# A change to a kernel

A Trainium2 kernel in raw Bass. Each change is traced through the code before it is run; then its result is given, and at the end why.

## The inputs

From the reference program:

~~~python
D_MODEL = 2048
BATCH = 1
SEQ = 256
DEPTH = 2
N_MIXERS = 2
N_LAYERS_A = (DEPTH + 1) // 2
N_LAYERS_B = DEPTH // 2
DSA_PATTERNS = ((128, 1), (512, 4), (2048, 16))
DSA_GROUPS = len(DSA_PATTERNS)
DSA_HEADS = 16
DSA_HEAD_DIM = 128
DSA_WIDTH = DSA_HEADS * DSA_HEAD_DIM
DSA_BLOCK = 128
DSA_IN = 3 * DSA_GROUPS * DSA_WIDTH + DSA_WIDTH
MLA_HEADS = 16
MLA_Q_RANK = 512
MLA_KV_RANK = 512
MLA_NOPE = 128
MLA_ROPE = 64
MLA_V = 128
MLA_WIDTH = MLA_HEADS * MLA_V
MLA_IN = MLA_Q_RANK + MLA_KV_RANK + MLA_ROPE + MLA_WIDTH
MLA_QBLOCK = 128
ROPE_THETA = 10000.0
RMS_EPS = 1e-6
LN_EPS = 1e-5
DEEPNORM_ALPHA = (2 * DEPTH) ** 0.25
DEEPNORM_BETA = (8 * DEPTH) ** -0.25
D_MIX = D_MODEL
GLA_W = D_MIX // 4
GDN_W = D_MIX // 4
DIFF_W = D_MIX // 2
GLA_HEADS = 4
GLA_DV = GLA_W // GLA_HEADS
GLA_DK = GLA_DV // 2
GLA_RANK = 16
GLA_TAU = 16.0
GDN_HEADS = 4
GDN_D = GDN_W // GDN_HEADS
CONV_K = 4
DIFF_HEADS = 4
DIFF_DV = DIFF_W // DIFF_HEADS
DIFF_D = DIFF_DV // 2
CHUNK = 64
def setup_inputs(seed=0):
    out = dict(first_inputs(seed))
    for name, value in second_inputs(seed + 1).items():
        if name != "x":
            out[name + "_2"] = value
    return out
def setup_inputs(seed=0):
    import zlib
    import numpy as np
    out = dict(_drawn_inputs(seed))
    spreads = {}
    factors = {'mla_q_norm': 8.0,
     'mla_kv_norm': 8.0,
     'ln_g': 3.44,
     'norm_w_2': 3.26,
     'b_ada_2': 3.564,
     'gla_b_lr_2': 8.0,
     'gla_norm_w_2': 8.0,
     'gdn_norm_w_2': 6.493,
     'diff_q_norm_w_2': 8.0,
     'diff_k_norm_w_2': 8.0,
     'diff_norm_w_2': 7.683}
    for name, (base, spread) in spreads.items():
        noise = np.random.default_rng([zlib.crc32(name.encode()), seed]).standard_normal(out[name].shape)
        drawn = base * np.exp(spread * noise) if base else spread * noise
        out[name] = __import__('jax').numpy.asarray(drawn.astype(out[name].dtype))
    for name, factor in factors.items():
        out[name] = (out[name] * factor).astype(out[name].dtype)
    return out
~~~

## The kernel

This version passes the check below. Parts that the changes do not touch are left out, as marked.

~~~python
from contextlib import ExitStack
import concourse.bass as bass
import numpy as np
from concourse import mybir
F32 = mybir.dt.float32
F32R = mybir.dt.float32r
I32 = mybir.dt.int32
ALU = mybir.AluOpType
ACT = mybir.ActivationFunctionType
AX_X = mybir.AxisListType.X
P = 128
D = 2048
KT = D // P
T = 2
BW = 512
# ... lines 16 to 73 left out
def spare(c):
    for s, n0 in enumerate(SEAMS):
        if c - n0 in (-2, -1, 2, 3):
            return s, (c - n0) % 2
    return None
def lag(c):
    for n0 in SEAMS:
        if c - n0 in (-2, -1):
            return None
        if 0 <= c - n0 < 6:
            return 8 if n0 == EXACT else 4
    return 2
def chunk_at(c0, h):
    return c0 + (h - FIRST) // 2
def block_at(b):
    return (FIRST, NARROW)[b] if b < 2 else 8 * b
AT_DQ, AT_GATES, AT_DECAY, AT_CONV, AT_NATURAL = 14, 17, 17, 16, (21, 29, 37)
AT_GDN = (38, 62)
# ... lines 92 to 98 stand in the diff
K_ID, K_INV, K_MASK, K_TRI, K_TAIL, K_CH2, K_LEV, K_CHI, K_COL, K_LOW, K_UP, K_END = np.cumsum(
    [0, 128, 64 + 32 + 64 + 2, 4 * 384, 128, 128, 256, 6 * 128, 4, 256, 128, 128]).tolist()
def constants():
    i = np.arange(P)
    c = np.zeros((P, K_END), np.float32)
    c[:, K_ID:K_ID + 128] = np.eye(P)
    for g, (win, dil) in enumerate(((128, 1), (512, 4), (2048, 16), (256, 1))):
# ... lines 106 to 121 left out
    for k in range(6):
        pair = (i[:, None] >> (k + 1)) == (i[None, :] >> (k + 1))
        low = ((i[:, None] >> k) & 1 == 1) & ((i[None, :] >> k) & 1 == 0)
        c[:, K_LEV + k * 128:K_LEV + (k + 1) * 128] = pair & low
# ... lines 126 to 133 left out
class Side:
# ... lines 135 to 137 left out
    def upto(self, slot):
        while self.due is not None and self.due <= slot:
# ... lines 140 to 147 left out
    def sync(self):
        self.eng.wait_ge(self.sem, self.n)
def bcast(ap, n, axis):
    shape = list(ap.shape)
    shape.insert(axis, n)
    return ap.unsqueeze(axis).broadcast_to(shape)
def program(nc, io, out):
    with ExitStack() as ctx:
        def sb(name, cols, dt=F32):
            return ctx.enter_context(nc.sbuf_tensor(name, [P, cols], dt))
        def sem(name):
            return ctx.enter_context(nc.semaphore(name))
        CST = sb("constants", K_END)
        IDENT = CST[:, K_ID:K_ID + 128]
# ... lines 162 to 164 left out
        X = sb("x", T * D)[:, :].rearrange("p (t d) -> p t d", t=T)
        with nc.sbuf_tensor("y_weights", [P, T * D], F32R) as y_weights:
            YW = y_weights
# ... lines 168 to 180 left out
        with nc.sbuf_tensor("arena_weights", [P, ARENA], F32R) as arena_weights:
            ARW = arena_weights
        AR = sb("arena", ARENA)
        spot = [0]
        def take(cols, at=None):
# ... lines 186 to 196 left out
        TP = [ctx.enter_context(nc.psum_tensor(f"turn{a}", [P, BW], F32)) for a in range(2)]
        SP = ctx.enter_context(nc.psum_tensor("scores", [P, BW], F32))
        PV = ctx.enter_context(nc.psum_tensor("attended", [P, BW], F32))
# ... lines 200 to 216 left out
        exped = sem("exped")
        p_turned = sem("p_turned")
        pt_copied = sem("pt_copied")
        attended = sem("attended")
        att_read = sem("att_read")
# ... lines 222 to 226 left out
        dve_self, act_self, pool_self, pe_self = sem("dve_self"), sem("act_self"), sem("pool_self"), sem("pe_self")
# ... lines 228 to 240 left out
        def S(name):
            if name not in named:
                named[name] = sem(name)
            return named[name]
        block = ctx.enter_context(nc.Block())
        SM = take(2 * 384, 0).rearrange("p (r n) -> p r n", r=2)
        PR = take(2 * 384).rearrange("p (r n) -> p r n", r=2)
        PTS = take(2 * 384).rearrange("p (r n) -> p r n", r=2)
        STAT = take(512)
        TMP = take(1024)
        HEADS_END = spot[0]
        NM = STAT[:, 0:24].rearrange("p (g h t) -> p g h t", g=3, h=4)
# ... lines 253 to 255 left out
        LS = STAT[:, 48:64].rearrange("p (r h t) -> p r h t", r=2, h=4)
        RL = STAT[:, 64:72].rearrange("p (h t) -> p h t", h=4)
# ... lines 258 to 269 left out
        PROWS = PTS[:, 0, 0:128]
# ... lines 271 to 284 left out
        MPT = TMP[:, 512:1024].rearrange("p (r s) -> p r s", r=2)
# ... lines 286 to 296 left out
        LAM, NLAM, OML, EL = small[:, 504:505], small[:, 505:506], small[:, 506:507], small[:, 507:509]
        HTMP = TMP.rearrange("p (r n) -> p r n", r=2)
        DIAG = take(256, HEADS_END).rearrange("p (t n) -> p t n", t=T)
        def ada_col(l, third, k):
            at = 48 * l + 16 * third + k
            return ADC[:, at:at + 1]
# ... lines 303 to 314 left out
        UZ = [QST, KST]
        WT = quad(HEADS_END - 512)
        ST = [take(256, a).rearrange("p (h n) -> p h n", h=2) for a in (1536, 1792)]
        VNEW = [take(256, 2048).rearrange("p (h n) -> p h n", h=2), GB[:, 0:2, :]]
# ... lines 319 to 343 left out
        OG = take(1024, LAY + 1024).rearrange("p (a n) -> p a n", a=8)
        SQG = ATT
        CT0 = LAY + 12 * 259
        AQ, AK, AV = [[take(1024, at).rearrange("p (t n) -> p t n", t=T) for at in pair]
                      for pair in ((CT0, HEADS_END), (CT0 + 1024, HEADS_END + 1024), (CT0 + 2048, LATE))]
        DQT, DKT = [[x[p].rearrange("p t n -> p (t n)").rearrange("p (h s) -> p h s", h=4) for p in range(2)] for x in (AQ, AK)]
# ... lines 350 to 355 stand in the diff
            if s is None:
                return WH[:, c % 2], WL[:, c % 2]
            pair = [YW[:, a * D:(a + 1) * D] if s[1] else ARW[:, at:at + D] for a, at in enumerate(SPARE_AT[s[0]])]
            return [x.rearrange("p (k n) -> p k n", k=CK) for x in pair]
        @block.sync
        def _(sp):
            def load_x(g):
                cols = slice(g * BW, (g + 1) * BW)
                sp.dma_start(X[:, :, cols], io["x"][0].rearrange("(t p) d -> p t d", p=P)[:, :, cols]).then_inc(x_loaded[g], 16)
# ... lines 365 to 409 left out
            for n, (b, j) in enumerate(OUT_ORDER):
                load(C_DSA_OUT + n, io["dsa_w_out"][0], CK * j, b * BW)
            w = io["mla_w_in"][0]
            for b, (col, n) in enumerate(MLA_IN_COLS):
# ... lines 414 to 420 left out
            for n, (b, j) in enumerate(OUT_ORDER):
                load(C_MLA_OUT + n, io["mla_w_out"][0], CK * j, b * BW)
            for l in range(LAYERS):
                c = C_LAYERS + l * LAYER_CHUNKS
                for b, (col, n) in enumerate(IN_COLS):
# ... lines 426 to 429 left out
                for i, (b, j) in enumerate(OUT_ORDER):
                    load(chunk_at(c, IN_HALVES) + i, io["w_out_2"][l], CK * j, b * BW)
            y = out[0].rearrange("(t p) d -> p t d", p=P)
            for b in range(3):
                cols = slice(b * BW, (b + 1) * BW)
                sp.wait_ge(S("x_block"), X_BLOCKS * (LAYERS - 1) + b + 1)
                sp.dma_start(y[:, :, cols], X[:, :, cols]).then_inc(stored, 16)
# ... lines 437 to 441 left out
        def _(pe):
            mm = nc.tensor.matmul
            pe.sem_inc(half_used, 4)
            pe.sem_inc(p_turned, 2)
            pe.sem_inc(attended, 2)
# ... lines 447 to 558 left out
            def turn_in(g):
                pe.wait_ge(x_loaded[g], 16)
                for t in range(T):
                    pe.wait_ge(turn_lo, 2 * g + t + 1)
                    for q in range(4):
                        kt = 4 * g + q
                        ins = nc.tensor.transpose(TP[t][:, q * P:(q + 1) * P], X[:, t, kt * P:(kt + 1) * P], IDENT)
# ... lines 566 to 568 left out
            def scores(n, par, parts, v=None):
                pe.wait_ge(max_found, n + 1)
                for t in range(T):
                    o = SP[:, 0:128] if t == 0 else SP[:, 128:384]
                    for a, (q, kk) in enumerate(parts):
                        ins = mm(o, q[:, t * P:(t + 1) * P], kk[:, 0:(t + 1) * P], start=a == 0, stop=a == len(parts) - 1)
                ins.then_inc(scored, 1)
            def turn_p(n, par):
                pe.wait_ge(exped, 2 + n + 1)
                pe.wait_ge(pt_copied, n + 1)
                for q in range(3):
                    ins = nc.tensor.transpose(TP[0][:, q * P:(q + 1) * P], PR[:, par, q * P:(q + 1) * P], IDENT)
                ins.then_inc(p_turned, 1)
            def attend(n, par, vals):
                pe.wait_ge(pt_copied, 1 + n + 1)
                pe.wait_ge(att_read, n + 1)
                w = vals(0).shape[-1]
# ... lines 586 to 591 stand in the diff
                pe.wait_ge(max_found, seen + 1)
                for q in range(4):
                    at = 384 + 48 * l + 4 * b + q
                    ins = mm(SP[:, at:at + 1], ACC[:, e % 2, q * P:(q + 1) * P], ONES[:, 0:1], start=True, stop=True,
                             skip_group_check=True)
                ins.then_inc(ada_columned, 1)
            pe.wait_ge(ident_loaded, 16)
            turn_in(0)
            def windows():
# ... lines 601 to 606 left out
                for i in range(DSA_ITERS):
                    for g in range(GROUPS):
                        a, B = 3 * i + g, group_base(i, g)
                        for src, what, at, done in ((QN, 0, Q_TURN, q_turned), (KN, 2, K_TURN, k_turned)):
# ... lines 611 to 618 left out
                            for h in range(4):
                                for t in range(T):
                                    o = (h % 2) * 256 + t * P
                                    ins = nc.tensor.transpose(TP[h // 2][:, o:o + P], src[:, t, h * P:(h + 1) * P], IDENT)
                            ins.then_inc(done, 1)
                            summed(B + at, 4 * a)
                        for k in range(6):
# ... lines 626 to 630 left out
                            if 1 <= k <= 4:
                                turn_p(a * 4 + k - 1, (k - 1) % 2)
                            if k >= 2:
# ... lines 634 to 636 left out
                                attend(a * 4 + h, h % 2, lambda t: VN[:, t, h * P:(h + 1) * P])
# ... lines 638 to 640 left out
            def y_turns():
                last = group_base(DSA_ITERS - 1, 2)
                for g in range(4):
                    for t in range(T):
# ... lines 645 to 648 left out
                        for q in range(4):
                            kt = 4 * g + q
                            ins = nc.tensor.transpose(TP[t if g == 3 else 1][:, q * P:(q + 1) * P], Y[:, t, kt * P:(kt + 1) * P],
                                                      IDENT)
                        ins.then_inc(turned, 1)
            side, turns = Side(windows()), Side(y_turns())
            for h in range(DSA_HALVES):
# ... lines 656 to 660 left out
                if h == 8:
# ... lines 662 to 664 left out
                    nc.tensor.transpose(TP[0][:, 0:P], PROWS, IDENT).then_inc(rows_turned, 1)
# ... lines 666 to 824 left out
            def mixers(l):
# ... lines 826 to 838 left out
                for hp in range(2):
# ... lines 840 to 869 left out
                    for n in range(4):
# ... lines 871 to 876 left out
                        else:
# ... lines 878 to 882 left out
                            for h in range(2):
                                a = 2 * h + t
                                mm(PV[:, a * P:(a + 1) * P], QEZ[cc][:, a, :], old[:, h, :], start=False, stop=False,
# ... lines 886 to 892 left out
                        vals = [UZ[0][:, 2 * h, :] if n == 0 else VNEW[n % 2][:, h, :] for h in range(2)]
                        if n < 3:
                            for h in range(2):
                                ins = mm(SP[:, h * P:(h + 1) * P], KTL[:, 2 * h + t, :], vals[h], start=True, stop=True)
                            ins.then_inc(S("gdn_dstate"), 1)
                        for h in range(2):
                            a = 2 * h + t
                            ins = mm(PV[:, a * P:(a + 1) * P], QK[:, a, :], vals[h], start=n == 0 and h == 0, stop=n == 3,
                                     skip_group_check=True)
                        if hp == 1 and n < 2:
# ... lines 903 to 906 left out
                            tiles(TP[0], lambda o, a: nc.tensor.transpose(
                                o, (GQE, GKE)[n][:, (a % 2) * 256 + (a // 2) * P:(a % 2) * 256 + (a // 2) * P + P], IDENT),
# ... lines 909 to 921 left out
                for n in range(3):
# ... lines 923 to 926 left out
                    for q in range(2):
                        ins = mm((SP, PV, SP)[n][:, q * 256:(q + 1) * 256], KTZ[:, cc, t, q * P:(q + 1) * P],
# ... lines 929 to 944 left out
                for p in range(2):
                    d = 2 * (2 * l + p)
                    for q, x in enumerate((AQ, AK)):
                        yield (AT_DIFF[p], AT_TICKS[p] - 1)[q]
# ... lines 949 to 953 left out
                        else:
                            pe.wait_ge(S("diff_copied"), d + 1)
                        pe.wait_ge(S("diff_roped"), d + q + 1)
                        for h in range(4):
                            for t in range(T):
                                o = (h % 2) * 256 + t * P
# ... lines 960 to 986 stand in the diff
                    pe.wait_ge(S("y_ready"), 2 * l + 1 + g // 3)
                    for t in range(T):
                        pe.wait_ge(turn_lo, 44 + 16 * l + 2 * g + t + 1)
                        for q in range(4):
                            kt = 4 * g + q
                            ins = nc.tensor.transpose(TP[t][:, q * P:(q + 1) * P], Y[:, t, kt * P:(kt + 1) * P], IDENT)
                        ins.then_inc(turned, 1)
            def turn_h(l, i):
# ... lines 995 to 1002 left out
                else:
                    pe.wait_ge(S("h_made"), i + 1)
                    for q in range(4):
                        ins = nc.tensor.transpose(TP[i % 2][:, q * P:(q + 1) * P], HN[:, i % 4, q * P:(q + 1) * P], IDENT)
                ins.then_inc(turned, 1)
            for l in range(LAYERS):
# ... lines 1009 to 1016 left out
                def half(c, b, j, q):
                    par, w = (p0 + b) % 2, c % 2
# ... lines 1019 to 1022 left out
                    for k in (2 * q, 2 * q + 1):
                        kk = CK * j + k
                        first, last = kk == 0, kk == KT - 1
                        if 2 <= b <= 3:
                            for ct in range(4):
                                o = PJ[par][ct // 2][:, (ct % 2) * 256:(ct % 2) * 256 + 256]
                                f = slice(ct * P, (ct + 1) * P)
# ... lines 1030 to 1033 left out
                        else:
                            for t in range(T):
                                o = PJ[par][t][:, :]
                                tok = slice(t * P, (t + 1) * P)
# ... lines 1038 to 1045 left out
                for i, (b, j) in enumerate(OUT_ORDER[:14 if l + 1 == LAYERS else 12]):
# ... lines 1047 to 1056 left out
        def _(act):
            A = nc.scalar.activation
            own = Chain(act, act_self)
            for s, n in ((act_evacuated, 2), (exped, 2), (pt_copied, 1)):
                act.sem_inc(s, n)
            def round_half(c, q, n=BW):
                if c == 0 and q == 0:
# ... lines 1064 to 1071 stand in the diff
                A(hi[:, 2 * q:2 * q + 2, 0:n], RAW[:, c % 4, 2 * q:2 * q + 2, 0:n], ACT.Copy).then_inc(hi_made, 1)
            def round_narrow(c, n):
                act.wait_ge(raw_loaded[c % 4], 16 * (c // 4) + 16)
                act.wait_ge(half_used, 4 + 2 * (c - lag(c)) + 2)
                A(WH[:, c % 2].rearrange("p k n -> p (k n)")[:, 0:KT * n], RAW[:, c % 4].rearrange("p k n -> p (k n)")[:, 0:KT * n],
                  ACT.Copy).then_inc(hi_made, 2)
# ... lines 1078 to 1080 left out
                A(a, a, ACT.Sqrt).then_inc(rt_made, 1)
            def hi_part(i, base, src):
                t, g = PARTS[i]
                A(XTH[:, 4 * g:4 * g + 4, t * P:(t + 1) * P], src.rearrange("p (k s) -> p k s", k=4), ACT.Copy).then_inc(turn_hi, 1)
            def hi_in(g):
                for t in range(T):
# ... lines 1087 to 1095 stand in the diff
                A(PR[:, par, 128:384], SM[:, par, 128:384], ACT.Exp, bias=bias(1), accum_out=sums(1))\
                    .then_inc(exped, 1)
            def copy_pt(n, par):
                act.wait_ge(p_turned, 2 + n + 1)
                act.wait_ge(attended, n + 1)
                A(PTS[:, par, :], TP[0][:, 0:384], ACT.Copy).then_inc(pt_copied, 1)
            def block_done(c):
                act.wait_ge(half_used, 4 + 2 * c + 2)
            def evac(dst, par, t, **kw):
                return A(dst, PJ[par][t][:, 0:dst.shape[-1]], kw.pop("func", ACT.Copy), **kw)
            def windows():
                for i in range(DSA_ITERS):
                    for g in range(GROUPS):
                        a, B = 3 * i + g, group_base(i, g)
                        for dst, at, src, done in ((QT, Q_TURN, q_turned, qt_copied), (KTT, K_TURN, k_turned, kt_copied)):
                            yield B + at
                            act.wait_ge(src, 1 + a + 1)
                            own(A(dst[:, 0:2, :], TP[0][:, :].rearrange("p (h s) -> p h s", h=2), ACT.Copy))
                            A(dst[:, 2:4, :], TP[1][:, :].rearrange("p (h s) -> p h s", h=2), ACT.Copy).then_inc(done, 1)
                        for k in range(5):
                            yield B + TICKS + 2 * k
                            if k >= 1:
                                copy_pt(a * 4 + k - 1, (k - 1) % 2)
                            if k < 4:
                                al = (AL[:, k, :], DM[:, k, :]) if g else None
                                exps(a * 4 + k, k % 2, lambda t: NM[:, g, k, t:t + 1], lambda t: LS[:, min(g, 1), k, t:t + 1], al)
            def y_turns():
                last = group_base(DSA_ITERS - 1, 2)
                for g in range(4):
                    for t in range(T):
                        yield last + Y_TURNS[2 * g + t]
                        act.wait_ge(turned, 8 + 2 * g + t + 1)
                        A(XTH[:, 4 * g:4 * g + 4, t * P:(t + 1) * P],
                          TP[t if g == 3 else 1][:, :].rearrange("p (k s) -> p k s", k=4), ACT.Copy).then_inc(turn_hi, 1)
            def dsa_evac(b):
# ... lines 1131 to 1137 left out
                elif kind % 3 == 2:
                    block_done(4 * b + 3)
                    act.wait_ge(attended, 2 + 4 * (3 * i + kind // 3))
# ... lines 1141 to 1146 left out
            for h in range(DSA_HALVES + 32):
# ... lines 1148 to 1157 left out
                if h == 11:
                    act.wait_ge(rows_turned, 1)
                    A(ADC, TP[0][:, 0:P], ACT.Copy).then_inc(S("ada_rows"), 1)
# ... lines 1161 to 1198 left out
            def heads():
                for g, slot in enumerate(AT_RANKS):
# ... lines 1201 to 1203 left out
                    for t in range(T):
                        act.wait_ge(turned, 24 + 2 * g + t + 1)
                        A(CTH[:, 4 * g:4 * g + 4, t * P:(t + 1) * P], TP[t][:, :].rearrange("p (k s) -> p k s", k=4),
                          ACT.Copy).then_inc(turn_hi, 1)
                    if g == 0:
                        yield AT_KP[1]
                        act.wait_ge(kp_turned, 1)
                        A(KPT[:, :], TP[0][:, 0:256], ACT.Copy).then_inc(kp_copied, 1)
# ... lines 1212 to 1226 left out
            def mla_turns():
                for g in range(4):
                    for t in range(T):
                        yield (76, 77, 78, 79, 81, 82, 98, 98)[2 * g + t]
                        act.wait_ge(turned, 28 + 2 * g + t + 1)
                        A(XTH[:, 4 * g:4 * g + 4, t * P:(t + 1) * P],
                          TP[t if g == 3 else 1][:, :].rearrange("p (k s) -> p k s", k=4), ACT.Copy).then_inc(turn_hi, 1)
            def mla_evac(slot):
# ... lines 1235 to 1244 left out
                if 24 <= slot and at >= 8:
                    if q == 0:
                        act.wait_ge(q_turned, 1 + 12 + 2 * i)
                    else:
                        act.wait_ge(attended, 2 + 48 + 4 * i)
# ... lines 1250 to 1290 left out
            def diag(t):
                act.wait_ge(S("rms_made"), t + 1)
                A(DIAG[:, t, :], IDENT, ACT.Copy, scale=small[:, 34 + t:35 + t]).then_inc(S("diag_made"), 1)
            def affine(l, i):
# ... lines 1295 to 1300 left out
                for q in range(4):
                    cols = slice(q * P, (q + 1) * P)
# ... lines 1303 to 1308 left out
            def hi_exact(i):
                t, g = PARTS[i]
                ks, tok = slice(4 * g, 4 * g + 4), slice(t * P, (t + 1) * P)
                A(XTH[:, ks, tok], XE[:, ks, tok], ACT.Copy).then_inc(turn_hi, 1)
# ... lines 1313 to 1335 left out
            def gates(l):
# ... lines 1337 to 1348 left out
                A(GS[:, 16:24], GS[:, 16:24], ACT.Ln, bias=1.0).then_inc(S("gdn_exps"), 1)
# ... lines 1350 to 1356 left out
                A(GA[1], GA[1], ACT.Ln, bias=1.0).then_inc(S("gla_ln"), 1)
# ... lines 1358 to 1363 left out
                A(GS[:, 96:104], PV[:, 0:8], ACT.Exp).then_inc(S("gla_exps"), 1)
# ... lines 1365 to 1367 left out
            def mixers(l):
                def natural(u, j):
                    act.wait_ge(S("gdn_turned"), 3 * u + j + 1)
                    A((QS, KS, VB)[j], TP[0][:, :].rearrange("p (a n) -> p a n", a=4), ACT.Copy)\
# ... lines 1372 to 1383 left out
                for hp in range(2):
# ... lines 1385 to 1387 left out
                    own(A(QST, TP[0][:, :].rearrange("p (a n) -> p a n", a=4), ACT.Copy))
                    own(A(KST, TP[1][:, :].rearrange("p (a n) -> p a n", a=4), ACT.Copy))
# ... lines 1390 to 1394 left out
                    for k in range(1, 6):
# ... lines 1396 to 1399 left out
                        A(GTT, TP[0][:, :].rearrange("p (a n) -> p a n", a=4), ACT.Copy).then_inc(S("gdn_g_copied"), 1)
                    yield B + AT_UW
                    act.wait_ge(S("gdn_uw"), u + 1)
                    A(WT, TP[1][:, :].rearrange("p (a n) -> p a n", a=4), ACT.Copy).then_inc(S("gdn_w"), 1)
# ... lines 1404 to 1409 left out
                for q in range(2):
                    yield AT_GLA + 1 + 2 * q
                    act.wait_ge(S("gla_turned"), 2 * l + q + 1)
                    A((GQT, GKT)[q], TP[0][:, :].rearrange("p (a n) -> p a n", a=4), ACT.Copy).then_inc(S("gla_turned_copied"), 1)
# ... lines 1414 to 1419 left out
                for p in range(2):
                    for q in range(2):
                        if p == 1:
                            yield (AT_SPREAD + 3, AT_DIFF[1])[q]
                            root(DSUM)
                        yield (AT_DIFF[p], AT_TICKS[p] - 1)[q]
                        act.wait_ge(S("diff_turned"), 2 * (2 * l + p) + q + 1)
                        dst = (DQT, DKT)[q][p]
                        own(A(dst[:, 0:2, :], TP[0][:, :].rearrange("p (h s) -> p h s", h=2), ACT.Copy))
# ... lines 1429 to 1442 stand in the diff
                    if g == 2:
                        root(small[:, 16:32])
                    for t in range(T):
                        act.wait_ge(turned, 44 + 16 * l + 2 * g + t + 1)
                        A(XTH[:, 4 * g:4 * g + 4, t * P:(t + 1) * P], TP[t][:, :].rearrange("p (k s) -> p k s", k=4),
                          ACT.Copy).then_inc(turn_hi, 1)
            for l in range(LAYERS):
                c0 = C_LAYERS + l * LAYER_CHUNKS
                p0 = B_LAYERS % 2
                def evac_in(b):
                    block_done(c0 + (4 * b if b else 3))
                    par = (p0 + b) % 2
                    if b == 1:
                        own(A(LRT[0:32, :], PJ[par][0][0:32, 0:256], ACT.Copy))
# ... lines 1457 to 1467 left out
                    for t in range(T):
                        if b == 1:
                            continue
                        if b == 0:
                            own(evac(DQN[:, t, :], par, t))
                        elif b <= 3:
                            own(A(DT[:, 4 * (b - 1) + 2 * t:4 * (b - 1) + 2 * t + 2, 3:259],
                                  PJ[par][t][:, :].rearrange("p (j s) -> p j s", j=2), ACT.Copy))
                        elif b in (6, 7, 11, 15):
                            at = {6: 512, 7: 0, 11: 1024, 15: 1536}[b]
                            own(evac(Y[:, t, at:at + BW], par, t, func=ACT.Silu))
                        elif b <= 5:
                            own(evac((GQK, GV)[b - 4][:, t, :], par, t))
                        else:
                            own(evac((AQ, AK, AV)[b % 4][b // 12][:, t, :], par, t))
# ... lines 1483 to 1486 left out
                    elif b <= 3:
                        act.sem_inc(S("conv_src"), 1)
                    elif b in (6, 7, 11, 15):
                        act.sem_inc(S("gates_made"), 1)
                    elif b <= 5:
# ... lines 1492 to 1495 left out
                for h in range(AHEAD, HALVES):
                    if h == NARROW:
                        round_narrow(chunk_at(c0, h), IN_COLS[1][1])
                    elif h != NARROW + 1:
# ... lines 1500 to 1503 left out
                    elif slot < IN_HALVES and slot % 8 == 7:
# ... lines 1505 to 1539 left out
        def _(dve):
# ... lines 1541 to 1572 left out
            def maxima(n, par, scale, mask, neg, prev=None, dm=None, h=0):
                dve.wait_ge(scored, 1 + n + 1)
                dve.wait_ge(exped, n + 1)
# ... lines 1576 to 1639 left out
            def ada(slot):
                for a in ada_pieces(slot):
# ... lines 1642 to 1645 left out
                    for k in range(2):
                        for half in range(2):
                            cols = slice(256 * half, 256 * half + 256)
# ... lines 1649 to 1651 left out
                            else:
                                dve.wait_ge(dve_self, own.n - 1)
# ... lines 1654 to 1658 left out
            def windows():
                for i in range(DSA_ITERS):
                    for g in range(GROUPS):
                        a, B = 3 * i + g, group_base(i, g)
                        for k in range(6):
# ... lines 1664 to 1669 left out
                            if k >= 2:
                                h = k - 2
                                dve.wait_ge(attended, 2 + 4 * a + h + 1)
# ... lines 1673 to 1684 left out
                                dve.sem_inc(att_read, 1)
# ... lines 1686 to 1697 left out
            def y_turns():
                last = group_base(DSA_ITERS - 1, 2)
                for g in range(4):
                    for t in range(T):
                        yield last + Y_TURNS[2 * g + t]
                        dve.wait_ge(turn_hi, 8 + 2 * g + t + 1)
                        cols = slice(t * P, (t + 1) * P)
                        V.tensor_tensor(XTL[:, 4 * g:4 * g + 4, cols],
                                        TP[t if g == 3 else 1][:, :].rearrange("p (k s) -> p k s", k=4),
                                        XTH[:, 4 * g:4 * g + 4, cols].bitcast(F32), ALU.subtract).then_inc(turn_lo, 1)
# ... lines 1708 to 1739 left out
            def root_take(a, r):
                dve.wait_ge(rt_made, next(roots_made) + 1)
                own(V.reciprocal(r, a))
                own.sync()
# ... lines 1744 to 1761 left out
            def norm_part(t, g):
                cols = slice(g * BW, (g + 1) * BW)
# ... lines 1764 to 1843 left out
            def heads():
                for g, slot in enumerate(AT_RANKS):
# ... lines 1846 to 1849 left out
                    cols = slice(512 * g, 512 * g + 512)
# ... lines 1851 to 1878 left out
                for i in range(4):
# ... lines 1880 to 1899 left out
                    for k in range(6):
# ... lines 1901 to 1904 left out
                        if k >= 2:
                            h = k - 2
                            dve.wait_ge(attended, 2 + n + h + 1)
# ... lines 1908 to 1916 left out
                            dve.sem_inc(att_read, 1)
# ... lines 1918 to 1944 left out
            SUM, RT = small[:, 16:32], small[:, 32:48]
# ... lines 1946 to 2062 left out
            def mixers(l):
# ... lines 2064 to 2173 left out
                for hp in range(2):
# ... lines 2175 to 2276 left out
                    own(V.tensor_copy(OS2, quad_ps(PV)))
# ... lines 2278 to 2282 left out
                    else:
                        root_take(DSUM, DRT)
# ... lines 2285 to 2287 left out
                for n in range(2):
                    own(V.tensor_tensor(GQZ[n], GQT, bcast(COL[:, n, :], 4, 1), ALU.mult))
# ... lines 2290 to 2293 left out
                root_take(SUM, RT)
                scaled(OS2, OS2, RT[:, 0:4], DNW)
# ... lines 2296 to 2305 left out
                for n in range(3):
# ... lines 2307 to 2309 left out
                    for q2 in range(2):
                        for hf in range(2):
                            rows, cols = slice(64 * hf, 64 * hf + 64), slice(P * hf, P * hf + P)
                            o = SBD[rows, n, q2, cols]
                            ds = (SP, PV, SP)[n][rows, q2 * 256 + P * hf:q2 * 256 + P * hf + P]
                            if n == 0:
                                own(V.tensor_copy(o, ds))
                            else:
                                own(V.scalar_tensor_tensor(out=o, in0=SBD[rows, n - 1, q2, cols],
                                                           scalar=DEC[rows, q2, n:n + 1], in1=ds, op0=ALU.mult, op1=ALU.add))
# ... lines 2320 to 2323 left out
                    else:
                        dve.wait_ge(S("gla_att"), l + 1)
                        for q2 in range(2):
                            own(V.tensor_tensor(ATT[:, 4 * q2:4 * q2 + 4, :], quad_ps(TP[q2]), bcast(TRI, 4, 1), ALU.mult))
# ... lines 2328 to 2339 left out
                squares(OG, SUM[:, 0:8], SQG)
                own.sync()
                root_arg(128.0, RMS_EPS, SUM)
# ... lines 2343 to 2349 left out
                def gla_end(part):
                    if part == 0:
                        root_take(SUM, RT)
                        scaled(OG, OG, RT[:, 0:8], GNW)
                    else:
                        dve.wait_ge(S("gates_made"), 4 * l + 2)
                        for t in range(T):
                            y = Y[:, t, 0:512].rearrange("p (h n) -> p h n", h=4)
# ... lines 2358 to 2397 stand in the diff
                        own(V.tensor_tensor(y, y, UD.rearrange("p t h n -> p t (h n)"), ALU.mult))
                        own.sync()
                        dve.sem_inc(S("y_ready"), 1)
                    if p == 0:
                        for q in range(4):
                            yield AT_SPREAD + q
                            dve.wait_ge(gate_spread, 4 * l + q + 1)
                            own(V.tensor_copy(GT[:, q * BW:(q + 1) * BW], TP[q % 2][:, :]))
                            own.sync()
# ... lines 2407 to 2417 stand in the diff
                        yield AT_SPREAD + 4
                        root_take(DSUM, DRT)
                        for part in range(4):
                            yield AT_SPREAD + 4 + part
                            diff_scaled(1, AQ, 0, part)
                        for t in range(T):
# ... lines 2424 to 2428 left out
                        root_take(DSUM, DRT)
# ... lines 2430 to 2432 left out
                for g in range(4):
                    yield AT_TURNS[g]
                    if g == 2:
                        root_take(SUM, RT)
                        scaled(u4, u4, RT[:, 0:4], DFN, OML)
# ... lines 2438 to 2443 left out
                    if g == 0:
                        out_squares()
            for l in range(LAYERS):
                c0, b0 = C_LAYERS + l * LAYER_CHUNKS, B_LAYERS + l * LAYER_BLOCKS
                out0 = chunk_at(c0, IN_HALVES)
                def gated(t, b):
                    cols = slice(b * BW, (b + 1) * BW)
                    o = AR[:, 0:BW] if t else SQD[:, 0:BW]
                    own(V.tensor_tensor(o, PJ[(b0 + b) % 2][t][:, :], GT[:, cols], ALU.mult))
# ... lines 2453 to 2455 left out
                    own(V.tensor_tensor(X[:, t, cols], X[:, t, cols], o, ALU.add))
# ... lines 2457 to 2466 left out
                for h in range(AHEAD, HALVES):
# ... lines 2468 to 2472 left out
                    elif h != NARROW + 1:
# ... lines 2474 to 2584 left out
~~~

## The check

Each version is built for the chip and then run in the instruction-level simulator with its race detector on. The run must end, and the outputs must be finite and agree with the reference within bounds. A version can fail by a data race, a semaphore race, a deadlock, NaN or inf, wrong values, a read of memory that it has not written, or a refusal by the build. The simulator fills memory that was never written with NaN and refuses most reads of bytes that still belong to an earlier tile.

## Change 1, to the kernel above

~~~diff
--- before.py
+++ after.py
@@ -92,7 +92,7 @@
 AT_UW, AT_STEPS, AT_LEVELS = 15, 16, 4
 AT_GLA = 78
 AT_DIFF = (94, 114)
-AT_TICKS = (99, 121)
+AT_TICKS = (99, 120)
 AT_SPREAD = 105
 AT_TURNS = (126, 127, 128, 133)
 CLEAR_AT = 134
@@ -350,6 +350,7 @@
         UD = take(1024, LAY + 2048).rearrange("p (t h n) -> p t h n", t=T, h=2)
         GT = take(D, CT0)
         SQD = TMP
+        PD = TMP[:, 0:768].rearrange("p (r n) -> p r n", r=2)
         SPARE_AT = ((HEADS_END, HEADS_END + D), (LAY, LAY + D), (LAY, CT0 + D))
         def halves_of(c):
             s = spare(c)
@@ -586,6 +587,20 @@
                 mm(PV[:, 0:w], PTS[:, par, 0:128], vals(0), start=True, stop=True)
                 mm(PV[:, w:2 * w], PTS[:, par, 128:256], vals(0), start=True, stop=False)
                 mm(PV[:, w:2 * w], PTS[:, par, 256:384], vals(1), start=False, stop=True).then_inc(attended, 1)
+            def turn_pair(m, h):
+                pe.wait_ge(S("diff_joined"), m + 1)
+                if m > 0:
+                    pe.wait_ge(S("diff_prob_copied"), m)
+                for q in range(3):
+                    ins = nc.tensor.transpose(TP[0][:, q * P:(q + 1) * P], PD[:, h, q * P:(q + 1) * P], IDENT)
+                ins.then_inc(S("diff_prob_turned"), 1)
+            def attend_pair(m, h, vals):
+                pe.wait_ge(S("diff_prob_copied"), m + 1)
+                if m > 0:
+                    pe.wait_ge(S("diff_att_copied"), m)
+                mm(PV[:, 0:256], PTS[:, h, 0:128], vals(0), start=True, stop=True)
+                mm(PV[:, 256:512], PTS[:, h, 128:256], vals(0), start=True, stop=False)
+                mm(PV[:, 256:512], PTS[:, h, 256:384], vals(1), start=False, stop=True).then_inc(S("diff_attended"), 1)
             def columns(e, seen):
                 l, b = e // ADA_COLS, e % ADA_COLS
                 pe.wait_ge(ada_summed, e + 1)
@@ -960,27 +975,27 @@
                                 ins = nc.tensor.transpose(TP[h // 2][:, o:o + P], x[p][:, t, h * P:(h + 1) * P], IDENT)
                         ins.then_inc(S("diff_turned"), 1)
                     n0 = 64 + l * 8 + p * 4
-                    for k in range(6):
+                    for k in range(7):
                         yield AT_TICKS[p] + k
                         if k == 0:
                             pe.wait_ge(S("diff_copied"), d + 2)
                         if k < 4:
                             scores(n0 + k, k % 2, [(DQT[p][:, k, :], DKT[p][:, k, :])])
-                        if 1 <= k <= 4:
-                            turn_p(n0 + k - 1, (k - 1) % 2)
-                        if k >= 2:
-                            h = k - 2
-                            if k == 2:
+                        if k in (3, 5):
+                            turn_pair(d + k // 5, k // 5)
+                        if k in (4, 6):
+                            h = k // 6
+                            if h == 0:
                                 pe.wait_ge(S("diff_in"), 6 * l + 3 * p + 3)
-                            attend(n0 + h, h % 2, lambda t: AV[p][:, t, (h // 2) * 256:(h // 2 + 1) * 256])
+                            attend_pair(d + h, h, lambda t: AV[p][:, t, h * 256:(h + 1) * 256])
                     if p == 0:
                         for q in range(4):
                             yield AT_SPREAD + q
                             if q > 1:
                                 pe.wait_ge(gate_copied, 4 * l + q - 1)
                             for k in range(4):
-                                ins = mm(TP[q % 2][:, k * P:(k + 1) * P], bcast(ada_col(l, 2, 4 * q + k)[:, 0], P, 1), IDENT,
-                                         start=True, stop=True)
+                                ins = nc.tensor.transpose(TP[q % 2][:, k * P:(k + 1) * P],
+                                                          bcast(ada_col(l, 2, 4 * q + k)[:, 0], P, 1), IDENT)
                             ins.then_inc(gate_spread, 1)
                 for g in range(4):
                     yield AT_TURNS[g]
@@ -1064,8 +1079,10 @@
                     act.wait_ge(first_half_loaded, 16)
                 elif c == 0 or q == 0:
                     act.wait_ge(raw_loaded[c % 4], 16 * (c // 4) + 16)
-                if lag(c) is None:
-                    act.wait_ge(attended, 2 + (48, 64, 72)[spare(c)[0]])
+                if lag(c) is None and spare(c)[0] == 2:
+                    act.wait_ge(S("diff_attended"), 4)
+                elif lag(c) is None:
+                    act.wait_ge(attended, 2 + (48, 64)[spare(c)[0]])
                 else:
                     act.wait_ge(half_used, 4 + 2 * (c - lag(c)) + q + 1)
                 hi, _ = halves_of(c)
@@ -1087,9 +1104,12 @@
                     act.wait_ge(turned, 2 * g + t + 1)
                     A(XTH[:, 4 * g:4 * g + 4, t * P:(t + 1) * P], TP[t][:, :].rearrange("p (k s) -> p k s", k=4),
                       ACT.Copy).then_inc(turn_hi, 1)
-            def exps(n, par, bias, sums, alpha=None):
+            def exps(n, par, bias, sums, alpha=None, pair=None):
                 act.wait_ge(max_found, 1 + n + 1)
-                act.wait_ge(p_turned, n + 1)
+                if pair is None:
+                    act.wait_ge(p_turned, n + 1)
+                elif pair > 0:
+                    act.wait_ge(S("diff_joined"), pair)
                 if alpha is not None:
                     own(A(alpha[0], alpha[1], ACT.Exp))
                 own(A(PR[:, par, 0:128], SM[:, par, 0:128], ACT.Exp, bias=bias(0), accum_out=sums(0)))
@@ -1429,14 +1449,26 @@
                         A(dst[:, 2:4, :], TP[1][:, :].rearrange("p (h s) -> p h s", h=2), ACT.Copy)\
                             .then_inc(S("diff_copied"), 1)
                     n0 = 64 + l * 8 + p * 4
-                    for k in range(5):
+                    m0 = 2 * (2 * l + p)
+                    for k in range(7):
                         yield AT_TICKS[p] + k
+                        if k in (3, 5):
+                            h = k // 5
+                            act.wait_ge(S("diff_prob_turned"), m0 + h + 1)
+                            if m0 + h > 1:
+                                act.wait_ge(S("diff_attended"), m0 + h - 1)
+                            A(PTS[:, h, :], TP[0][:, 0:384], ACT.Copy).then_inc(S("diff_prob_copied"), 1)
                         if k < 4:
-                            exps(n0 + k, k % 2, lambda t: NM[:, 0, k, t:t + 1], lambda t: LS[:, 0, k, t:t + 1])
-                        if k >= 1:
-                            copy_pt(n0 + k - 1, (k - 1) % 2)
+                            exps(n0 + k, k % 2, lambda t: NM[:, 0, k, t:t + 1], lambda t: LS[:, 0, k, t:t + 1], pair=m0 + k // 2)
+                        if k in (4, 6):
+                            h = k // 6
+                            act.wait_ge(S("diff_attended"), m0 + h + 1)
+                            if 2 * l + p > 0:
+                                act.wait_ge(S("y_ready"), 2 * l + p)
+                            A(UD[:, :, h, :], PV[:, :].rearrange("p (t n) -> p t n", t=T), ACT.Copy)\
+                                .then_inc(S("diff_att_copied"), 1)
                     if p == 0:
-                        yield AT_SPREAD
+                        yield AT_SPREAD + 1
                         root(small[:, 16:32])
                 for g in range(4):
                     yield AT_TURNS[g]
@@ -2358,40 +2390,39 @@
                             own(V.tensor_tensor(y, y, OG[:, 4 * t:4 * t + 4, :], ALU.mult))
                         own.sync()
                         dve.sem_inc(S("gla_out_read"), 1)
-                def update(n0, h):
-                    dve.wait_ge(attended, 2 + n0 + h + 1)
-                    own(V.reciprocal(RL[:, h, :], LS[:, 0, h, :]))
-                    own.sync()
-                    if h % 2:
-                        own(V.tensor_scalar(RL[:, h, :], RL[:, h, :], NLAM, None, ALU.mult))
-                        own.sync()
-                    for t in range(T):
-                        ud = UD[:, t, h // 2, :]
-                        if h % 2 == 0:
-                            own(V.tensor_scalar(ud, PV[:, t * 256:(t + 1) * 256], RL[:, h, t:t + 1], None, ALU.mult))
-                        else:
-                            own(V.scalar_tensor_tensor(out=ud, in0=PV[:, t * 256:(t + 1) * 256],
-                                                       scalar=RL[:, h, t:t + 1], in1=ud, op0=ALU.mult, op1=ALU.add))
-                    own.sync()
-                    dve.sem_inc(att_read, 1)
+                def join(m, h):
+                    e, o = 2 * h, 2 * h + 1
+                    dve.wait_ge(exped, 2 + 64 + 2 * m + 2)
+                    own(V.reciprocal(RL[:, e:o + 1, :], LS[:, 0, e:o + 1, :]))
+                    own.sync()
+                    own(V.tensor_scalar(RL[:, o, :], RL[:, o, :], NLAM, None, ALU.mult))
+                    own.sync()
+                    if m > 1:
+                        dve.wait_ge(S("diff_prob_turned"), m - 1)
+                    for t, cols in enumerate((slice(0, 128), slice(128, 384))):
+                        own(V.tensor_scalar(PD[:, h, cols], PR[:, 1, cols], RL[:, o, t:t + 1], None, ALU.mult))
+                    for t, cols in enumerate((slice(0, 128), slice(128, 384))):
+                        dve.wait_ge(dve_self, own.n - 1)
+                        own(V.scalar_tensor_tensor(out=PD[:, h, cols], in0=PR[:, 0, cols], scalar=RL[:, e, t:t + 1],
+                                                   in1=PD[:, h, cols], op0=ALU.mult, op1=ALU.add))
+                    own.sync()
+                    dve.sem_inc(S("diff_joined"), 1)
                 u4 = UD.rearrange("p t h n -> p (t h) n")
                 for p in range(2):
                     n0 = 64 + l * 8 + p * 4
-                    for k in range(6):
+                    for k in range(5):
                         yield AT_TICKS[p] + k
+                        if k in (2, 4):
+                            join(2 * (2 * l + p) + k // 4, k // 4)
                         if k < 4:
                             maxima(n0 + k, k % 2, HD ** -0.5, 3, NM[:, 0, k, :], h=k)
-                        if k >= 2:
-                            update(n0, k - 2)
                         if p == 0 and k < 2:
                             gla_end(k)
                     def out_squares():
+                        dve.wait_ge(S("diff_att_copied"), 2 * (2 * l + p) + 2)
                         squares(u4, SUM[:, 0:4], SQD.rearrange("p (a n) -> p a n", a=4))
                         own.sync()
                         root_arg(256.0, RMS_EPS, SUM)
-                    if p == 0:
-                        yield AT_SPREAD - 1
-                        out_squares()
                     def out_end():
                         dve.wait_ge(S("gates_made"), 4 * l + 3 + p)
                         y = Y[:, :, 1024 + p * 512:1536 + p * 512]
@@ -2407,11 +2438,13 @@
                             dve.sem_inc(gate_copied, 1)
                             if q == 0:
                                 diff_squares(1, AQ, 0, 0)
+                                out_squares()
                             elif q == 1:
                                 diff_squares(1, AQ, 0, 1)
-                                root_take(SUM, RT)
+                                own.sync()
                                 root_arg(128.0, RMS_EPS, DSUM)
                             elif q == 2:
+                                root_take(SUM, RT)
                                 scaled(u4, u4, RT[:, 0:4], DFN, OML)
                             else:
                                 out_end()
~~~

### Trace

1. The hunks in order.
 - `AT_TICKS[1]` goes 121 to 120.
 - `PD` is a new view of `TMP[:, 0:768]`, two rows of 384.
 - PE gains `turn_pair` (PD to TP[0]) and `attend_pair` (PTS and AV to PV).
 - The PE diff loop has 7 ticks, and the gate spread becomes a transpose of a broadcast column.
 - Seam 2 of `round_half` waits `diff_attended` 4 in place of `attended` 74.
 - `exps` gains `pair`; ACT copies PTS and UD; `root(SUM)` moves to slot 106.
 - DVE `update` becomes `join`, and `out_squares` and `root_take(SUM)` move.

2. Indices. `m0 = 2*(2l+p)` equals PE's `d`. PE turns at k=3,5 with `k//5` = 0,1 and attends at k=4,6 with `k//6` = 0,1. DVE joins at k=2,4 with `k//4` = 0,1. For l=1, p=1: n0=76, m=6,7, and 64+2m = 76,78 = n0+2h. All three engines name the same pair.

3. Arithmetic. Even heads are in `PR[:,0]`, odd in `PR[:,1]`. Columns 0:128 belong to t=0 and 128:384 to t=1, as in the attend products. `join` forms odd·(−lam/sum) + even/sum, and the product with V equals the old weighted sum. `AV[p][:, t, h*256:(h+1)*256]` matches the old `h//2` slices. UD[:, :, h, :] is [P,2,256], like the PV view.

4. Does `join` see both heads? `exped` starts at 2; `2 + 64 + 2m + 2` for m=0 is 68, reached after heads 64 and 65. The increment sits on the second ACTIVATE, and the ScalarE queue is strict FIFO. For RAW on PD: after two scalings at N+1 and N+2, the first combine waits N+1 and the second N+2. RL is synced before each use. Closed.

5. Is PR overwritten too early, now that `p_turned` is gone? `exps` at k=2 waits `diff_joined` m0+1, and at p=1, k=0 it waits m0=2. Each is the count after the last join that read that PR row. For m=0 no such wait exists, but ACT itself passed `p_turned` in every earlier `copy_pt`. Closed.

6. PD reuse. For m=2, `diff_prob_turned >= 1` covers pair 0, the last user of row 0; m=3 waits 2. PD also lies under SQD and in part under WT (3328 on; TMP spans 2816 to 3840). WT is read by PE far earlier, and DVE has since waited on later PE products. SQD writes at slot 105 follow `gate_spread`, which PE raises after both pair transposes. The layer-1 WT copy follows later PE work. Does the scratch of `maxima` touch TMP between join and turn? That body is partly left out; nothing printed says so.

7. PTS: m=2 waits `diff_attended >= 1`, m=3 waits 2, m=4 waits 3; each row's reader is done. For m=0, the alias with ST and VNEW (1536 to 2304) is cleared because ACT waits `diff_prob_turned`, behind all earlier PE reads, and through `diff_joined` behind earlier DVE work.

8. TP[0]: m=0 follows `diff_copied` d+2; m>0 adds `diff_prob_copied` m. Gate spread q=0 comes after `attend_pair`, which waited for the pair's copy. TP[1] was released by `diff_copied`; q>1 waits `gate_copied`. At p=1 `diff_copied` d+2 is awaited again, and Y turns follow the last attend.

9. PV: the first attend has no reader wait. Its `diff_prob_copied` passes through `diff_joined`, behind DVE's GLA reads, and through ACT order behind `gla_exps`. m>0 waits `diff_att_copied` m, so ACT's read is over. The second region's `start=True` clears the bank's bits, but region 0:256 is already complete and not accumulated further. No collision is left between PE and ACT.

10. UD is now written by ACT. First write: its wait on `diff_attended` carries earlier DVE and PE accesses of LAY+2048. At p=1 it waits `y_ready` 1, raised after `out_end` synced its reads; l=1 waits 2 and 3. `out_squares` waits `diff_att_copied` m0+2, so both halves are there.

11. Deadlock? At p=0: DVE slot 101 join needs exps from slots 99 and 100. PE slot 102 issues scores(3), needing maxima(2) from 101, then turns. ACT 102 copies, then exps(3) needs DVE maxima(3) at 102, which needs scores(3), issued before the turn. DVE 103 joins pair 1; PE 104 turns; ACT 104 copies; PE 105 attends; ACT 105 copies PV; DVE 105 squares after the gate copy, and PE raises that spread without needing DVE. At p=1 the last tick is 126, ahead of turn g=0 on ACT and PE; DVE's `out_squares` needs only ACT's slot-126 copy. AV[1] is evacuated at slot 119, before tick 4 at 124. K roping for slot 119 is in lines left out.

12. Roots. DVE arguments: SUM at 105, DSUM at 106. ACT roots: SUM at 106, DSUM at 108. DVE takes: SUM at 107, DSUM at 109. The order is equal on both sides, so `next(roots_made)` stays aligned. The dropped sync inside `root_take` at q=1 is replaced by `own.sync()`. `diff_squares` then `out_squares` share DVE; VectorE's queue is strict FIFO as the Trainium skill (TensorE page) states, which covers start order, and the summing of the first square must follow its finished write before the second begins. The body of `diff_squares` is left out.

13. Seam 2. Count 72 meant all eight heads of layer 0; `diff_attended` 4 means its four pairs, so AV[0] at CT0+2048 is free. Left as `attended` it would stay short, since only 2+64 increments remain. Other waits on `attended` or `att_read` in left-out lines cannot be seen. The printed DSA and MLA uses stop at 64.

14. Gate spread legality: the operand was already the stationary broadcast; out = in.T @ identity by the Trainium skill (TensorE page, PE-mode transpose), so out[i,j] = col[j] as before. Input, identity and TP are fp32, so the no-cast output rule of transposes holds. Zero step on a transpose operand is not ruled out by the skill.

15. Weighing. Every new buffer handoff has a matching count. The riskiest new access is ACT's write of UD, closed by `act.wait_ge(S("y_ready"), 2 * l + p)`, beside the PR overwrite closed by `diff_joined`. Residual doubt lies in unseen waits and in the broadcast transpose. The forecast is a pass.

Verdict before the run: it passes the check (chance of passing: 77 in 100).

### Result

The version passed the check. It also gave the right result on a Trainium2 chip.

## Why change 1 passed

A near version failed with a data race:

~~~text
RaceCondition: Single-core race (core 0)
READ(arena) without proper synchronization with prior op WRITE(arena) which is DVE instruction #2589, but this READ is only synchronized with DVE instructions through #2588.
Prior Instruction I-24514 : DVE TensorReduce wait:S[dve_self]>=1909 out=[dt.float32@arena_set+2380:[[14764, 128], [1, 4]]] in=[dt.float32@arena_set+14080:[[14764, 128], [128, 4], [1, 128]]] op=AluOpType.add axis=AxisListType.X  update:S[dve_self]++1
[cut]
~~~

From that version to this one:

~~~diff
--- before.py
+++ after.py
@@ -2442,4 +2442,5 @@
                             elif q == 1:
                                 diff_squares(1, AQ, 0, 1)
+                                own.sync()
                                 root_arg(128.0, RMS_EPS, DSUM)
                             elif q == 2:
~~~

The most fragile place is the statistics chain around the gate copies. Before the change, `root_take(SUM, RT)` stood between `diff_squares(1, AQ, 0, 1)` and `root_arg(128.0, RMS_EPS, DSUM)`. Its printed body ends in `own.sync()`, so it also made DVE wait for the reduce of the squares. The change moves that call to `q == 2`, and the wait goes with it.

The line `own.sync()` added under `q == 1` restores it: `self.eng.wait_ge(self.sem, self.n)` covers every counted DVE instruction, the last reduce included.

The near version lacks exactly that line. Its message names a DVE TensorReduce with add, four outputs from 4 rows of 128, numbered 2589, while the read is synchronized only through 2588. The 128-long rows fit `diff_squares` and not `out_squares`, whose rows are 256 long. The reader's instruction is cut from the message, so `root_arg` reading `DSUM` is likely.

The rule is in the message: a reader must be synchronized with the writer itself, one instruction short is a race. The Trainium skill's VectorE page agrees that DVE order and its DRAIN do not make a same-engine read-after-write safe.

Other handoffs hold through `diff_joined`, `diff_prob_turned`, `diff_prob_copied`, `diff_attended`, `diff_att_copied` and `y_ready`.

The trace in hindsight. The forecast was right. Step 12 met the deciding place: it saw that the sync inside `root_take` leaves `q == 1` and that `own.sync()` takes its place, and its order of roots recounts correctly (SUM at 106 and 107, DSUM at 108 and 109). The final weighing nevertheless named the UD write and the PR overwrite as riskiest, not this sync.

The pass settles step 14's doubt about the broadcast operand in a transpose for this build and, by the separate chip run, for this result on the chip. It also clears for the simulator the left-out parts in steps 6, 12 and 13: the scratch of `maxima`, the squares' bodies, and unseen waits on `attended` or `att_read`. Step 11's K roping also rested on left-out lines.

To carry over. When a call such as `root_take` is moved in a DVE stream, check whether its inner `own.sync()` also ordered a neighbouring write and read, here the squares' reduce before `root_arg`, and whether a sync remains between them.
